# Down-projection phase: earlier preparation of the shared operand sums, deeper stream lead, moved residual loads, and a reordered final normalisation

A Trainium2 kernel in Tile, reviewed for correctness before it was run.

## The reference

~~~python
import math
import jax, jax.numpy as jnp
from jax import lax
import numpy as np
D_MODEL = 1024
BATCH = 1
SEQ = 1024
DEPTH = 1
N_DIFF_HEADS = 4
DIFF_HEAD_DIM = 64
DIFF_WIDTH = N_DIFF_HEADS * 2 * DIFF_HEAD_DIM
N_MLA_HEADS = 4
MLA_NOPE_DIM = 128
MLA_ROPE_DIM = 64
MLA_QK_DIM = MLA_NOPE_DIM + MLA_ROPE_DIM
MLA_V_DIM = 128
MLA_Q_RANK = 384
MLA_KV_RANK = 256
MLA_WIDTH = N_MLA_HEADS * MLA_V_DIM
MIX_WIDTH = DIFF_WIDTH + MLA_WIDTH
IN_WIDTH = 3 * DIFF_WIDTH + MLA_Q_RANK + MLA_KV_RANK + MLA_ROPE_DIM
IN_SPLITS = [DIFF_WIDTH, 2 * DIFF_WIDTH, 3 * DIFF_WIDTH,
             3 * DIFF_WIDTH + MLA_Q_RANK, 3 * DIFF_WIDTH + MLA_Q_RANK + MLA_KV_RANK]
D_FF = -(-8 * D_MODEL // (3 * 256)) * 256
N_MOD = 6
Q_BLOCK = 128
ROPE_THETA = 10000.0
EPS = 1e-6
kernel_name = "hybrid_diffattn_mla_adaln_block"
def rms_norm(x, g):
    xf = x.astype(jnp.float32)
    y = xf * lax.rsqrt(jnp.mean(xf * xf, axis=-1, keepdims=True) + EPS)
    return (y * g.astype(jnp.float32)).astype(x.dtype)
def apply_rope(x, cos, sin):
    half = x.shape[-1] // 2
    x1, x2 = x[..., :half], x[..., half:]
    return jnp.concatenate([x1 * cos - x2 * sin, x1 * sin + x2 * cos], axis=-1)
def _scores(q, k, start, end, scale):
    s = jnp.einsum('bqhd,bkhd->bhqk', q[:, start:end], k[:, :end],
                   preferred_element_type=jnp.float32)
    return s * scale
def diff_attention(q1, q2, k1, k2, v, lam, slopes):
    S = q1.shape[1]
    scale = DIFF_HEAD_DIM ** -0.5
    outs = []
    for start in range(0, S, Q_BLOCK):
        end = start + Q_BLOCK
        rel = jnp.arange(start, end)[:, None] - jnp.arange(end)[None, :]
        causal = rel >= 0
        alibi = -slopes[:, None, None] * rel.astype(jnp.float32)[None]
        s1 = jnp.where(causal, _scores(q1, k1, start, end, scale) + alibi, -jnp.inf)
        s2 = jnp.where(causal, _scores(q2, k2, start, end, scale) + alibi, -jnp.inf)
        p = jax.nn.softmax(s1, axis=-1) - lam * jax.nn.softmax(s2, axis=-1)
        outs.append(jnp.einsum('bhqk,bkhd->bqhd', p.astype(v.dtype), v[:, :end]))
    return jnp.concatenate(outs, axis=1)
def causal_attention(q, k, v, scale):
    S = q.shape[1]
    outs = []
    for start in range(0, S, Q_BLOCK):
        end = start + Q_BLOCK
        causal = (jnp.arange(start, end)[:, None] - jnp.arange(end)[None, :]) >= 0
        s = jnp.where(causal, _scores(q, k, start, end, scale), -jnp.inf)
        p = jax.nn.softmax(s, axis=-1)
        outs.append(jnp.einsum('bhqk,bkhd->bqhd', p.astype(v.dtype), v[:, :end]))
    return jnp.concatenate(outs, axis=1)
def hybrid_mixer(h, w_in, lq1, lk1, lq2, lk2, g_diff_out, g_q_lat, w_q_up,
                 g_kv_lat, w_kv_up, w_out, cos, sin, lambda_init):
    B, S, _ = h.shape
    proj = h @ w_in
    dq, dk, dv, q_lat, kv_lat, k_rope = jnp.split(proj, IN_SPLITS, axis=-1)
    dq = dq.reshape(B, S, N_DIFF_HEADS, 2, DIFF_HEAD_DIM)
    dk = dk.reshape(B, S, N_DIFF_HEADS, 2, DIFF_HEAD_DIM)
    dv = dv.reshape(B, S, N_DIFF_HEADS, 2 * DIFF_HEAD_DIM)
    lam = (jnp.exp(jnp.sum(lq1.astype(jnp.float32) * lk1.astype(jnp.float32)))
           - jnp.exp(jnp.sum(lq2.astype(jnp.float32) * lk2.astype(jnp.float32)))
           + lambda_init)
    slopes = 2.0 ** (-8.0 * jnp.arange(1, N_DIFF_HEADS + 1, dtype=jnp.float32) / N_DIFF_HEADS)
    o_diff = diff_attention(dq[..., 0, :], dq[..., 1, :], dk[..., 0, :], dk[..., 1, :],
                            dv, lam, slopes)
    o_diff = rms_norm(o_diff, g_diff_out) * (1.0 - lambda_init)
    q = (rms_norm(q_lat, g_q_lat) @ w_q_up).reshape(B, S, N_MLA_HEADS, MLA_QK_DIM)
    q_nope, q_pe = q[..., :MLA_NOPE_DIM], q[..., MLA_NOPE_DIM:]
    q_pe = apply_rope(q_pe, cos[:, None, :], sin[:, None, :])
    kv = (rms_norm(kv_lat, g_kv_lat) @ w_kv_up).reshape(B, S, N_MLA_HEADS, MLA_NOPE_DIM + MLA_V_DIM)
    k_nope, v = kv[..., :MLA_NOPE_DIM], kv[..., MLA_NOPE_DIM:]
    k_pe = apply_rope(k_rope, cos, sin)
    k_pe = jnp.broadcast_to(k_pe[:, :, None, :], (B, S, N_MLA_HEADS, MLA_ROPE_DIM))
    q_full = jnp.concatenate([q_nope, q_pe], axis=-1)
    k_full = jnp.concatenate([k_nope, k_pe], axis=-1)
    o_mla = causal_attention(q_full, k_full, v, MLA_QK_DIM ** -0.5)
    merged = jnp.concatenate([o_diff.reshape(B, S, DIFF_WIDTH),
                              o_mla.reshape(B, S, MLA_WIDTH)], axis=-1)
    return merged @ w_out
def swiglu(h, w_gate, w_up, w_down):
    return (jax.nn.silu(h @ w_gate) * (h @ w_up)) @ w_down
def setup_inputs(seed: int = 0) -> dict:
    key = jax.random.key(seed)
    ks = jax.random.split(key, 24)
    f32 = jnp.float32
    def w(k, fan_in, fan_out, mult=1.0):
        return jax.random.normal(k, (DEPTH, fan_in, fan_out), f32) * (fan_in ** -0.5) * mult
    def gain(k, n):
        return 1.0 + 0.1 * jax.random.normal(k, (DEPTH, n), f32)
    gate_offset = jnp.repeat(jnp.array([0.0, 0.0, 1.0, 0.0, 0.0, 1.0], f32), D_MODEL)
    return {
        "x": jax.random.normal(ks[0], (BATCH, SEQ, D_MODEL), f32),
        "c": jax.random.normal(ks[1], (BATCH, D_MODEL), f32),
        "w_ada": w(ks[2], D_MODEL, N_MOD * D_MODEL, 0.1),
        "b_ada": 0.02 * jax.random.normal(ks[3], (DEPTH, N_MOD * D_MODEL), f32) + gate_offset[None],
        "g_mix": gain(ks[4], D_MODEL),
        "w_in": w(ks[5], D_MODEL, IN_WIDTH),
        "lambda_q1": 0.1 * jax.random.normal(ks[6], (DEPTH, DIFF_HEAD_DIM), f32),
        "lambda_k1": 0.1 * jax.random.normal(ks[7], (DEPTH, DIFF_HEAD_DIM), f32),
        "lambda_q2": 0.1 * jax.random.normal(ks[8], (DEPTH, DIFF_HEAD_DIM), f32),
        "lambda_k2": 0.1 * jax.random.normal(ks[9], (DEPTH, DIFF_HEAD_DIM), f32),
        "g_diff_out": gain(ks[10], 2 * DIFF_HEAD_DIM),
        "g_q_lat": gain(ks[11], MLA_Q_RANK),
        "w_q_up": w(ks[12], MLA_Q_RANK, N_MLA_HEADS * MLA_QK_DIM),
        "g_kv_lat": gain(ks[13], MLA_KV_RANK),
        "w_kv_up": w(ks[14], MLA_KV_RANK, N_MLA_HEADS * (MLA_NOPE_DIM + MLA_V_DIM)),
        "w_out": w(ks[15], MIX_WIDTH, D_MODEL),
        "g_ffn": gain(ks[16], D_MODEL),
        "w_ffn_gate": w(ks[17], D_MODEL, D_FF),
        "w_ffn_up": w(ks[18], D_MODEL, D_FF),
        "w_ffn_down": w(ks[19], D_FF, D_MODEL),
        "g_final": 1.0 + 0.1 * jax.random.normal(ks[20], (D_MODEL,), f32),
    }
def reference(x, c, w_ada, b_ada, g_mix, w_in, lambda_q1, lambda_k1, lambda_q2, lambda_k2,
              g_diff_out, g_q_lat, w_q_up, g_kv_lat, w_kv_up, w_out, g_ffn,
              w_ffn_gate, w_ffn_up, w_ffn_down, g_final):
    S = x.shape[1]
    inv_freq = ROPE_THETA ** (-jnp.arange(0, MLA_ROPE_DIM, 2, dtype=jnp.float32) / MLA_ROPE_DIM)
    ang = jnp.arange(S, dtype=jnp.float32)[:, None] * inv_freq[None, :]
    cos = jnp.cos(ang).astype(x.dtype)
    sin = jnp.sin(ang).astype(x.dtype)
    c_act = jax.nn.silu(c)
    for l in range(DEPTH):
        lambda_init = 0.8 - 0.6 * math.exp(-0.3 * l)
        mod = c_act @ w_ada[l] + b_ada[l]
        sh_a, sc_a, g_a, sh_f, sc_f, g_f = jnp.split(mod[:, None, :], N_MOD, axis=-1)
        h = rms_norm(x, g_mix[l]) * (1.0 + sc_a) + sh_a
        x = x + g_a * hybrid_mixer(h, w_in[l], lambda_q1[l], lambda_k1[l], lambda_q2[l],
                                   lambda_k2[l], g_diff_out[l], g_q_lat[l], w_q_up[l],
                                   g_kv_lat[l], w_kv_up[l], w_out[l], cos, sin, lambda_init)
        h = rms_norm(x, g_ffn[l]) * (1.0 + sc_f) + sh_f
        x = x + g_f * swiglu(h, w_ffn_gate[l], w_ffn_up[l], w_ffn_down[l])
    return rms_norm(x, g_final)
_drawn_inputs = setup_inputs
def setup_inputs(seed=0):
    import zlib
    import numpy as np
    out = dict(_drawn_inputs(seed))
    spreads = {}
    factors = {'lambda_q1': 200.0,
     'lambda_k2': 200.0,
     'g_q_lat': 6.939,
     'g_kv_lat': 4.117,
     'lambda_k1': 8.0}
    for name, (base, spread) in spreads.items():
        noise = np.random.default_rng([zlib.crc32(name.encode()), seed]).standard_normal(out[name].shape)
        drawn = base * np.exp(spread * noise) if base else spread * noise
        out[name] = __import__('jax').numpy.asarray(drawn.astype(out[name].dtype))
    for name, factor in factors.items():
        out[name] = (out[name] * factor).astype(out[name].dtype)
    return out
~~~

## The kernel before

This version passed the check below.

Parts that the change does not touch are left out, as marked.

~~~python
from contextlib import ExitStack
import numpy as np
import concourse.bass as bass
import concourse.tile as tile
from concourse import mybir
F32 = mybir.dt.float32
F32R = mybir.dt.float32r
AF = mybir.ActivationFunctionType
ALU = mybir.AluOpType
P = 128
S = 1024
D = 1024
KT = 8
NF = 22
EPS = 1e-6
SLOPES = [0.25, 0.0625, 0.015625, 0.00390625]
MLA_SCALE = 192 ** -0.5
NBUF = 49
LT = 4
PD = 1
DSP = 2
ALLOW = [(0, 'rope'), (12, ('qup', 2)), (25, None)]
SPILL = 'gpsimd'
DS = 4
ND = 2
LA = 5
PUMP = (1, 1)
LC = 1
KEEP = [(n, (0, b)) for n in ("qn", "kn", "qp") for b in range(2)]
LEAD = 2
COMB = lambda h, i: i < 5 or i%2
ND0 = 3
WOE = [('vector', 'gpsimd', None), ('vector', 'gpsimd', None), ('vector', 'gpsimd', None), ('vector', 'gpsimd', None), ('gpsimd', 'vector', None), ('gpsimd', 'vector', None), ('gpsimd', 'vector', None), ('gpsimd', 'vector', None)]
WOL = {-9: 0, -8: 1, -7: 2, -3: 3, 2: 5, 4: 7}
WOD = {1: [0], 3: [1], 5: [2]}
AL = {6: 0, 7: 2}
FILL0 = (1, 1, 1, 1)
LEAD2 = 4
GSP = 'gpsimd'
AHEAD = 4
DN = 4
LV = 2
NFILL = 20
GQ = 18
GK = 3
LA0 = 2
QRE = 'gpsimd'
ORD0 = [(1, 1), (0, 1), (0, 2), (1, 2), (0, 2), (0, 0), (0, 0), (0, 0), (1, 0), (1, 0), (1, 0), (1, 0)]
IT0 = (0, 4, 1, 2, 3, 5, 6, 7)
NLATE = 1
DLEAD = 3
class Stream:
    def __init__(self, ahead):
        self.items = []
        self.index = {}
        self.d = 0
        self.p = 0
        self.ahead = ahead
        self.end = 0
    def allow(self, name=None):
        self.end = len(self.items) if name is None else self.index[name] + 1
    def add(self, name, dma, prep):
        self.index[name] = len(self.items)
        self.items.append((dma, prep))
    def load(self, n=1):
        for _ in range(n):
            if self.d < len(self.items):
                self.items[self.d][0]()
                self.d += 1
    def pump(self, n=1):
        for _ in range(n):
            if self.p >= self.end:
                return
            while self.d <= self.p:
                self.load()
            self.items[self.p][1]()
            self.p += 1
            while self.d < min(self.p + self.ahead, self.end):
                self.load()
    def need(self, name):
        self.end = max(self.end, self.index[name] + 1)
        while self.p <= self.index[name]:
            self.pump()
def emit(ctx, tc, a, out, dbg=None, rec=None):
    nc = rec or tc.nc
    con = ctx.enter_context(tc.tile_pool(name="con", bufs=1))
    sp = ctx.enter_context(tc.tile_pool(name="sp", bufs=1))
    sm = ctx.enter_context(tc.tile_pool(name="sm", bufs=1))
    pp = ctx.enter_context(tc.tile_pool(name="pp", bufs=1, space=bass.MemoryType.PSUM))
    dr = ctx.enter_context(tc.tile_pool(name="dr", bufs=1, space=bass.MemoryType.DRAM))
# ... lines 91 to 94 left out
    def slot(shape, dt, name):
# ... lines 96 to 98 left out
        return sp.tile([P] + list(shape), dt, name=n, tag="s", bufs=NBUF)
    def psd():
        return pp.tile([P, 2, 512], F32, name=nm("psd"), tag="d", bufs=ND)
    def psb():
        return pp.tile([P, 512], F32, name=nm("psb"), tag="b", bufs=8 - 2 * ND)
    def small(w, name, bufs=6):
        return sm.tile([P, w], F32, name=nm(name), tag=name, bufs=bufs)
    def f(ap):
        return ap.bitcast(F32)
    ld = nc.sync.dma_start
    mm = nc.tensor.matmul
    pin = tc.keep_in_program_order
    sd = getattr(nc, SPILL).dma_start
    deferred = []
    def defer(n, fn):
        deferred.append([n, fn])
    def tick():
        for e in deferred:
# ... lines 117 to 125 left out
    def pn(ins):
        if pinned[0]:
            pin(ins)
    def sub(eng, o, x, y):
        pn(eng.tensor_tensor(out=o, in0=x, in1=y, op=ALU.subtract))
    def split(raw, hi, lo, eng=None, heng=None):
        if heng is None:
            pn(nc.scalar.copy(hi, raw))
        else:
            pn(heng.tensor_copy(hi, raw))
        sub(eng or nc.vector, lo, raw, f(hi))
    vecs = slot([1024], F32, "vecs")
    ld(out=vecs[:78, 0:128], in_=a["vecs"])
    ident = con.tile([P, P], F32, name="ident")
    nc.scalar.dma_start(out=ident, in_=a["ident"])
    ones = con.tile([P, P], F32, name="ones")
    nc.vector.memset(ones, 1.0)
    mhalf = con.tile([P, 8], F32, name="mhalf")
    nc.vector.memset(mhalf, -0.5)
    warm = con.tile([P, 1], F32, name="warm")
    nc.scalar.activation(warm, ones[:, 0:1], AF.Silu)
    V = con.tile([P, 78], F32, name="V")
    V1 = con.tile([P, 48], F32, name="V1")
    cact = con.tile([P, 8], F32, name="cact")
    acol = con.tile([P, 2, 8], F32, name="acol")
    fcol = con.tile([P, 2, 8], F32, name="fcol")
    g08 = con.tile([P, 1], F32, name="g08")
    rsd = con.tile([P, 4, 8], F32, name="rsd")
    rs1 = con.tile([P, 4, 8], F32, name="rs1")
    neglam = con.tile([P, 1], F32, name="neglam")
    ssall = con.tile([P, 8, 2], F32, name="ssall")
    xr = {}
    def load_x(t):
        xr[t] = slot([1024], F32, "x")
        pn(ld(out=xr[t], in_=a["x"][t * P:(t + 1) * P, :]))
    wz = slot([1024], F32R, "wz")
    pn(nc.vector.tensor_copy(wz[:, 0:512], ones[:, 0:1].to_broadcast([P, 512])))
# ... lines 163 to 176 left out
    def b1col(sec, j):
        return V1[:, 8 * sec + j:8 * sec + j + 1]
    def rstd_of(ss, n, w=1, out_=None):
        r = out_ if out_ is not None else small(w, "rstd")
        pn(nc.gpsimd.tensor_scalar(out=r, in0=ss, scalar1=1.0 / n, scalar2=EPS, op0=ALU.mult, op1=ALU.add))
        pn(nc.gpsimd.tensor_tensor(out=r, in0=r, in1=mhalf[:, 0:w], op=ALU.pow))
        return r
    W = {}
    CHUNKS = {0: 1, 1: 1, 2: 2, 4: 2, 6: 2}
    adar = {}
    adac = {}
    def load_ada(k, q):
# ... lines 189 to 191 left out
        adar[k, q] = slot([per, 256 * n], F32, "ada")
        pn(ld(out=adar[k, q], in_=src[:, q * per:(q + 1) * per, :]))
    def ada_kt(k, kt):
        n = CHUNKS[k]
        per = 4 // n
        return adar[k, kt // per][:, kt % per, :]
    def ada_sum(k, kts, sb=False):
# ... lines 199 to 201 left out
        e = adac[k]
        if not sb and e[0] is None:
            e[0] = psb()
        for kt in kts:
# ... lines 206 to 218 left out
    def ada_cols(k):
        n = CHUNKS[k]
        ps, acc, _ = adac.pop(k)
        for s in range(2 * n):
            pn(mm(ps[:, s:s + 1], lhsT=acc[:, s * 128:(s + 1) * 128], rhs=ones[:, 0:1], start=True, stop=True))
        sc = ps[:, 0:2 * n].rearrange("p (k s) -> p s k", s=2)
        return lambda: acol_of(k, n, sc[:, 0, :], sc[:, 1, :])
    raws = {}
    def witem(st, name, src, shape, eng=None, split_=None, view=None):
        def dma():
            raws[name] = slot(shape, F32, "raw")
            ld(out=raws[name], in_=src)
        def prep():
            hi = slot(shape, F32R, "whi")
            lo = slot(shape, F32R, "wlo")
            split(raws[name], hi, lo, eng)
            W[name] = (hi, lo)
            del raws[name]
        st.add(name, dma, prep)
    st = Stream(5)
    win = a["w_in"]
    raww = {}
    def load_w(k):
        raww[k] = slot([1024], F32, "raw")
        pn(ld(out=raww[k], in_=win[k * P:(k + 1) * P, 0:1024]))
    def whi(k, eng=None):
        W["s0", k] = (slot([1024], F32R, "whi"), slot([1024], F32R, "wlo"))
# ... lines 246 to 249 left out
    def wlo(k):
        hi, lo = W["s0", k]
        sub(nc.gpsimd, lo, raww.pop(k), f(hi))
    for t in range(4):
        load_x(t)
# ... lines 255 to 268 left out
    def ada_items(sec, done):
        its = []
        for kt in range(8):
            def dma(kt=kt):
                raws[("ad", sec, kt)] = slot([1024], F32, "adr")
                ld(out=raws[("ad", sec, kt)], in_=a["w_ada"][kt * P:(kt + 1) * P, sec * 1024:(sec + 1) * 1024])
            def prep(kt=kt):
                src = raws.pop(("ad", sec, kt))
                c = cact[:, kt:kt + 1]
                if kt == 0:
# ... lines 279 to 283 left out
                if kt == 7:
                    acc = accs.pop(sec)
                    defer(3, lambda: done(acc))
            its.append((("ad", sec, kt), dma, prep))
        return its
    gbc = {}
    def row_bc(sec):
        def dma():
            raws[("gb", sec)] = slot([1024], F32, "gbr")
            ld(out=raws[("gb", sec)], in_=a["b_ada"][0:1, sec * 1024:(sec + 1) * 1024].to_broadcast([P, 1024]))
        def done(acc):
# ... lines 295 to 365 left out
    def scratch(name, shape):
        scr[name] = dr.tile(shape, F32, name="scr_" + name)
# ... lines 368 to 373 left out
    scratch("qp", [2, 2, P, 2, 512])
    def evac(ps, scale, hi, lo):
        if scale == 1.0:
            nc.scalar.copy(hi, ps)
# ... lines 378 to 381 left out
    def evac_qk(ps, m, hf):
        E = slot([2, 512], F32R, "E")
# ... lines 384 to 456 left out
    def g1_0(k, z):
        if z == 0 and k < 7:
            h_T(0, k + 1)
        if z == 1 and k == 0:
            ada_sum(2, range(2))
            ada_cols(1)()
# ... lines 463 to 465 left out
            for j in (2, 3):
                whi(j)
                wlo(j)
        if z == 1 and k in (1, 3, 5):
            n = k + 3
            if n < 8:
# ... lines 472 to 476 left out
            if n < 8:
                ada_sum(n, range(3, 6))
        if z == 1 and k in (2, 4, 6):
            h_split(0, k + 1)
            n = k + 2
            if n < 8:
                ada_sum(n, range(6, 8))
                for j in (n, n + 1):
                    whi(j)
                    wlo(j)
        if k == 6 and z == 1:
            st.ahead = 5
            st.allow(("ad", 2, 3))
# ... lines 490 to 523 left out
    KB = {}
    lat = {}
    def lat_q(t):
        d = psb()
        for k in range(8):
            A = [z[:, (t % 4) * 128:(t % 4 + 1) * 128] for z in h_op(t // 4, k)]
            mm3(d[:, 0:384], A, [z[:, k % 2, :] for z in W["lq", k // 2]], k == 0, k == 7)
        n = slot([384], F32, "latq")
        ss = small(1, "ssq")
        nc.scalar.activation(n, d[:, 0:384], AF.Square, accum_out=ss)
        nc.scalar.activation(n, d[:, 0:384], AF.Copy, scale=rstd_of(ss, 384))
        lat["q", t] = n
    def lat_k(t):
        d = psb()
        for k in range(8):
            A = [z[:, (t % 4) * 128:(t % 4 + 1) * 128] for z in h_op(t // 4, k)]
            mm3(d[:, 0:320], A, [z[:, k % 3, :] for z in W["lk", k // 3]], k == 0, k == 7)
        n = slot([640], F32, "latk")
        ss = small(1, "ssk")
        nc.scalar.activation(n[:, 0:256], d[:, 0:256], AF.Square, accum_out=ss)
        rk = rstd_of(ss, 256)
        cs = raws["rope"][:, t, 0, :]
        sn = raws["rope"][:, t, 1, :]
        x = n[:, 512:576]
        nc.scalar.copy(x, d[:, 256:320])
# ... lines 549 to 556 left out
    def lat_T(kind, hf):
        dst, n, col = (ql, 3, 72) if kind == "q" else (kvl, 2, 75)
        pair = None
        for c in range(3):
# ... lines 561 to 570 left out
            if c < n:
                gcol = V[:, col + c:col + c + 1]
                nc.scalar.activation(hi, ps, AF.Copy, scale=gcol)
                nc.vector.scalar_tensor_tensor(out=lo, in0=ps, scalar=gcol, in1=f(hi), op0=ALU.mult, op1=ALU.subtract)
                dst[hf, c] = (hi, lo)
            else:
# ... lines 577 to 579 left out
    def evac_E(ps, scale, name, idx):
        E = slot([2, 512], F32R, "E")
        evac(ps, scale, E[:, 0, :], E[:, 1, :])
        if (name, idx) in KEEP:
            op[(name,) + idx] = E
# ... lines 585 to 597 left out
    def up_qpe(hf):
        for tt in range(4):
# ... lines 600 to 602 left out
            for k in range(3):
                A = [z[:, tt * 128:(tt + 1) * 128] for z in ql[hf, k]]
                B = [z.rearrange("p (h c) -> p h c", c=192)[:, :, 128:192] for z in W["qup", k]]
# ... lines 606 to 608 left out
            x = o.rearrange("p (h c) -> p h c", c=64)
            cs = raws["rope"][:, t, 0, :].unsqueeze(1).to_broadcast([P, 4, 64])
            sn = raws["rope"][:, t, 1, :]
            t1, t2 = n[:, 0, 0], n[:, 0, 1]
            nc.vector.tensor_tensor(out=t1, in0=x, in1=cs, op=ALU.mult)
# ... lines 614 to 621 left out
    def up_qpe_T(hf):
        for hp in range(2):
            E = slot([2, 512], F32R, "qp")
            for b in range(2):
                d = psb()
                for tt in range(4):
                    nc.tensor.transpose(d[:, tt * 128:(tt + 1) * 128],
                                        qr[hf, tt][:, hp * 2 + b].rearrange("p u c -> p (u c)"), ident)
                nc.scalar.activation(E[:, b, :], d, AF.Copy, scale=-1.0)
                nc.vector.scalar_tensor_tensor(out=E[64:128, b, :], in0=d[64:128], scalar=-1.0, in1=f(E[64:128, b, :]),
                                               op0=ALU.mult, op1=ALU.subtract)
            if ("qp", (hp, hf)) in KEEP:
                op["qp", hp, hf] = E
# ... lines 635 to 637 left out
    def up_v(hf, tt):
        d = psb()
        for k in range(2):
            A = [z[:, tt * 128:(tt + 1) * 128] for z in kvl[hf, k]]
            B = [z.rearrange("p (h c) -> p h c", c=256)[:, :, 128:256] for z in W["kvup", k]]
# ... lines 643 to 645 left out
    tabs = con.tile([P, 2, 1024], F32, name="tabs")
    pin(ld(out=tabs, in_=a["tabs"]))
    lam = slot([256], F32, "lam")
    ld(out=lam, in_=a["lam"].to_broadcast([P, 256]))
    lsum = small(2, "lsum")
    lj = slot([64], F32, "lj")
    for u in range(2):
        nc.vector.tensor_tensor_reduce(out=lj, in0=lam[:, u * 128:u * 128 + 64], in1=lam[:, u * 128 + 64:u * 128 + 128],
                                       op0=ALU.mult, op1=ALU.add, scale=1.0, scalar=0.0, accum_out=lsum[:, u:u + 1])
    nc.scalar.activation(lsum, lsum, AF.Exp)
    nc.vector.tensor_tensor(out=neglam, in0=lsum[:, 0:1], in1=lsum[:, 1:2], op=ALU.subtract)
    nc.vector.tensor_scalar(out=neglam, in0=neglam, scalar1=-1.0, scalar2=-0.2, op0=ALU.mult, op1=ALU.add)
    st2 = Stream(2)
    def row_item(key, src, sec, eng=nc.gpsimd, leng=None, heng=None):
        def dma():
            raws[key] = slot([1024], F32, "raw")
            ld(out=raws[key], in_=src)
        def prep():
            r = raws.pop(key)
            hi = slot([1024], F32R, "dhi")
            lo = slot([1024], F32R, "dlo")
            eng.tensor_tensor(out=r, in0=r, in1=gbc[sec], op=ALU.mult)
            split(r, hi, lo, leng, heng)
            W[key] = (hi, lo)
        st2.add(key, dma, prep)
    scratch("g", [NF, P, 1024])
    LO, HI = slice(0, 512), slice(512, 1024)
    stt = {}
    def dn_item(i, c):
        key = ("dn", i, c)
        ga = scr["g"][2 * c:2 * c + 2]
        wa = a["w_down"][2 * c * P:(2 * c + 2) * P, :].rearrange("(f p) n -> f p n", p=P)
        g0, g1, w0, w1 = ga[0], ga[1], wa[0], wa[1]
        def dma():
            r = slot([2, 512], F32, "raw")
            q = None
            if i in "57":
                q = slot([2, 512], F32, "raw")
                if i == "5":
                    ld(out=r, in_=ga[:, :, HI].rearrange("f p t -> p f t"))
                    ld(out=q, in_=w0.rearrange("p (f n) -> p f n", f=2))
                else:
                    ld(out=r, in_=g0.rearrange("p (f n) -> p f n", f=2))
                    ld(out=q, in_=wa[:, :, HI].rearrange("f p t -> p f t"))
            else:
                x, y = {"1": (g0[:, LO], w0[:, LO]), "2": (g1[:, LO], w1[:, LO]), "6": (g0[:, LO], w1[:, HI]),
                        "3": (g1[:, LO], w1[:, HI]), "4": (g1[:, HI], w1[:, LO])}[i]
                ld(out=r[:, 0, :], in_=x)
                ld(out=r[:, 1, :], in_=y)
            raws[key] = (r, q)
        def prep():
            r, q = raws.pop(key)
            v = nc.vector
            if i == "5":
                z = stt[c] = slot([2, 512], F32, "stt")
                v.tensor_tensor(out=z[:, 0, :], in0=r[:, 0, :], in1=r[:, 1, :], op=ALU.add)
                sub(v, z[:, 1, :], q[:, 1, :], q[:, 0, :])
                r = z
            elif i == "6":
                z = stt[c]
                sub(v, z[:, 0, :], z[:, 0, :], r[:, 0, :])
                sub(v, z[:, 1, :], r[:, 1, :], z[:, 1, :])
                r = z
            elif i == "7":
                sub(v, r[:, 0, :], r[:, 0, :], r[:, 1, :])
                sub(v, r[:, 1, :], q[:, 1, :], q[:, 0, :])
            elif i == "3":
                sub(v, r[:, 0, :], r[:, 0, :], stt[c][:, 0, :])
            elif i == "4":
                sub(v, r[:, 1, :], stt.pop(c)[:, 1, :], r[:, 1, :])
            hi = slot([2, 512], F32R, "dhi")
            lo = slot([2, 512], F32R, "dlo")
            split(r, hi, lo)
            W[key] = (hi, lo)
        st2.add(key, dma, prep)
    for k in range(8):
        row_item(("wo", k), a["w_out"][k * P:(k + 1) * P, :], 2, *(e and getattr(nc, e) for e in WOE[k]))
    def ops_items(kind, c):
        key = (kind, c)
        def raw(u):
            def dma():
                raws[key, u] = slot([8, 128], F32, "raw")
                ld(out=raws[key, u], in_=a["w_" + kind][2 * c + u])
            return dma
        def pair(name, src):
            n = src.shape[1]
            hi = slot([n, 128], F32R, "whi")
            lo = slot([n, 128], F32R, "wlo")
            split(src, hi, lo)
            for z in range(n // 4):
                W[name[z], c, kind] = (hi[:, 4 * z:4 * z + 4, :], lo[:, 4 * z:4 * z + 4, :])
        def first():
            pair("12", raws[key, 0])
        def sums():
            r1, r2 = raws[key, 0], raws[key, 1]
            s = slot([8, 128], F32, "ssum")
            t = slot([8, 128], F32, "ssum")
            add = nc.gpsimd.tensor_tensor
            add(out=s[:, 0:4, :], in0=r2[:, 0:4, :], in1=r2[:, 4:8, :], op=ALU.add)
            sub(nc.gpsimd, s[:, 4:8, :], s[:, 0:4, :], r1[:, 0:4, :])
            pair("56", s)
            sub(nc.gpsimd, t[:, 0:4, :], r1[:, 0:4, :], r2[:, 0:4, :])
            sub(nc.gpsimd, t[:, 4:8, :], r1[:, 4:8, :], s[:, 4:8, :])
            raws[key, 2] = t
        def third():
            pair("73", raws.pop((key, 2)))
        def fourth():
            raws.pop((key, 0))
            r = raws.pop((key, 1))
            w = slot([8, 128], F32R, "w4")
            split(r[:, 4:8, :], w[:, 0:4, :], w[:, 4:8, :])
            W["4", c, kind] = (w[:, 0:4, :], w[:, 4:8, :])
        none = lambda: None
        return [(("A",) + key, raw(0), first), (("S",) + key, raw(1), sums), (("T",) + key, none, third),
                (("D",) + key, none, fourth)]
    NP = NF // 2
    KINDS = ("gate", "up")
    late_ada = row_bc(5)
    for c in range(NP):
        its = [it for kind in KINDS for it in ops_items(kind, c)]
        for z in IT0 if c == 0 else range(8):
            st2.add(*its[z])
        if c >= 1:
            for _ in range(2):
                if late_ada:
                    st2.add(*late_ada.pop(0))
    ORDER = "1256734"
    for i in ORDER:
        for c in range(NP):
            dn_item(i, c)
    def load_t(key, src):
        t = slot([2, 512], F32R, "op")
        if key[0] in ("A", "Q", "K"):
            for u in range(2):
                l = {"A": 0, "Q": 1, "K": u}[key[0]]
                ld(out=f(t[u * 64:(u + 1) * 64]), in_=src[l].rearrange("(m r) t -> r m t", m=2))
        else:
            ld(out=f(t), in_=src)
        op[key] = t
    def loads_of(kind, h, hf):
        r = []
        if kind == "D":
            r.append(lambda: load_t(("A", h, hf), scr["q"][h, hf]))
            for b in range(hf + 1):
                r.append(lambda b=b: load_t(("K", h, b), scr["k"][h, b]))
            r.insert(1, lambda: load_t(("Q", h, hf), scr["q"][h, hf]))
            for b in range(hf + 1):
                r.append(lambda b=b: load_t(("DV", h, b), scr["dv"][h, b].rearrange("p l t d -> p l (t d)")))
        else:
            if h % 2 == 0 and ("qp", (h // 2, hf)) not in KEEP:
                r.append(lambda: load_t(("qp", h // 2, hf), scr["qp"][h // 2, hf]))
            for n in ("qn", "kn"):
                if (n, (h, hf)) not in KEEP:
                    r.append(lambda n=n: load_t((n, h, hf), scr[n][h, hf]))
            r.append(lambda: load_t(("MV", h, hf), scr["mv"][h, hf].rearrange("p l t d -> p l (t d)")))
        return r
    MG = {}
    su = {}
    PT = {}
    def softmax_in(n, src, L, tab, scale, st_, m):
        s, nb, rs = st_["s"][m], st_["nb"], st_["rs"]
        nc.vector.tensor_tensor_reduce(out=s, in0=src, in1=tab, op0=ALU.add, op1=ALU.min, scale=scale, scalar=3.0e38,
                                       accum_out=nb[:, m:m + 1])
        nc.scalar.activation(s, s, AF.Exp, bias=nb[:, m:m + 1], scale=-1.0, accum_out=rs[:, m:m + 1])
    def score_parts(n, unit):
        kind, h, i = unit
        L = 128 * (i + 1)
        hq, qo = i // 4, (i % 4) * 128
        w = 2 if kind == "D" else 1
        e = {"L": L, "nb": small(w, "nb"), "rs": small(w, "rs"), "rr": small(w, "rr")}
        su[n] = e
        if kind == "D":
# ... lines 818 to 850 left out
    def mid(n, unit):
        e = su[n]
        kind, h, i = unit
        nc.vector.reciprocal(e["rr"], e["rs"])
        if kind == "D":
            nc.vector.tensor_scalar(out=e["nb"][:, 0:1], in0=e["rs"][:, 0:1], scalar1=e["rr"][:, 1:2], scalar2=neglam,
                                    op0=ALU.mult, op1=ALU.mult)
            nc.gpsimd.tensor_copy(rs1[:, h, i:i + 1], e["rr"][:, 0:1])
# ... lines 859 to 871 left out
    def t_parts(n, unit):
# ... lines 873 to 875 left out
        for g in range(i // 4 + 1):
            def part(g=g):
# ... lines 878 to 891 left out
                nc.scalar.copy(hi, src)
                sub(nc.vector, lo, src, f(hi))
            r.append(part)
        return r
    def pv(kind, h, j):
# ... lines 897 to 914 left out
        o = o_[:, 0:256]
        sq = slot([256], F32, "sq")
        nc.scalar.activation(hi, o, AF.Copy, scale=g08)
        nc.vector.scalar_tensor_tensor(out=lo, in0=o, scalar=g08, in1=f(hi), op0=ALU.mult, op1=ALU.subtract)
        nc.scalar.activation(sq, o, AF.Square)
        def norm():
            o = psb()
            for u in range(2):
                mm(o[:, 256 + u:257 + u], lhsT=sq[:, u * 128:(u + 1) * 128], rhs=ones[:, 0:1], start=True, stop=True)
            r = rsd[:, h, 2 * j:2 * j + 2]
            r1 = rs1[:, h, 2 * j:2 * j + 2]
# ... lines 926 to 953 left out
    for z, u in enumerate(ms):
        while len(ds) > 0 and (nds - len(ds)) * DSP <= z:
            units.append(ds.pop(0))
        units.append(u)
    units += ds
    NU = len(units)
    NS = NU + LT + 2
# ... lines 961 to 967 left out
    def step(n, LA):
        k = 0
        while loads and (loads[0][0] <= n or (k < 2 and loads[0][0] <= n + LA)):
            loads.pop(0)[1]()
            k += 1
        sc = score_parts(n, units[n]) if n < NU else []
        tp = t_parts(n - LT, units[n - LT]) if LT <= n < NU + LT else []
        for z in range(2):
            if z < len(tp):
                tp[z]()
            if z == 0 and 1 <= n < NU + 1:
                mid(n - 1, units[n - 1])
            if z < len(sc):
# ... lines 981 to 983 left out
        if LT + 1 <= n < NU + LT + 1:
            kind, h, i = units[n - LT - 1]
            if i % 2 == 1:
                pv(kind, h, i // 2)
            su.pop(n - LT - 1)
        tick()
    x1 = {}
    xn = {}
    h2 = {}
    def heads(o, hds, n, t):
        hf, c0 = t // 4, (t % 4) * 128
        for z, hd in enumerate(hds):
            L_ = [MG[hd, hf][:, l, c0:c0 + 128] for l in range(2)]
            mm3(o, L_, [y[:, n * 512:(n + 1) * 512] for y in W["wo", hd]], z == 0, z == len(hds) - 1)
    def wout_d(t):
        r = x1[t] = slot([1024], F32, "x1")
        ld(out=r, in_=a["x"][t * P:(t + 1) * P, :])
        for hd in range(4):
            for n in range(2):
# ... lines 1003 to 1007 left out
    for t in range(8):
        d = psb()
        for k in range(8):
            A = [z[:, (t % 4) * 128:(t % 4 + 1) * 128] for z in h_op(t // 4, k)]
# ... lines 1012 to 1044 left out
    n0 = done
    for z, (cost, fn) in enumerate(fill):
        fn()
        for q, name in ALLOW:
            if z == q:
# ... lines 1050 to 1071 left out
    def wout_m(t):
        r = x1[t]
        d = psd()
        for n in range(2):
            heads(d[:, n, :], range(4, 8), n, t)
        nc.vector.tensor_tensor(out=r, in0=d.rearrange("p a b -> p (a b)"), in1=r, op=ALU.add)
    scratch("x1", [8, P, 1024])
    def norm2(t):
        n = xn[t] = slot([1024], F32, "xn")
        ss = small(1, "ss")
        nc.scalar.activation(n, x1[t], AF.Square, accum_out=ss)
        nc.vector.tensor_scalar(out=n, in0=x1[t], scalar1=rstd_of(ss, D), scalar2=None, op0=ALU.mult)
        sd(out=scr["x1"][t], in_=x1.pop(t))
    A = {}
    sa = {}
    def act(h, z, jp):
        s = sa[h, z, jp] = slot([2, 512], F32, "ht")
        for j in range(2):
            k = 4 * z + 2 * jp + j
            ps = psb()
            for t in range(4):
                nc.tensor.transpose(ps[:, t * 128:(t + 1) * 128], xn[h * 4 + t][:, k * 128:(k + 1) * 128], ident)
            nc.scalar.activation(s[:, j, :], ps, AF.Identity, scale=fcol[:, 0, k:k + 1], bias=fcol[:, 1, k:k + 1])
    def aop(n, jp, src):
        hi, lo = A[n, jp] = (slot([2, 512], F32R, "ah"), slot([2, 512], F32R, "al"))
# ... lines 1097 to 1100 left out
    def act_ps(z, jp):
        d = psd()
        for j in range(2):
            k = 4 * z + 2 * jp + j
            for t in range(4):
                nc.tensor.transpose(d[:, j, t * 128:(t + 1) * 128], xn[4 + t][:, k * 128:(k + 1) * 128], ident)
            nc.scalar.activation(d[:, j, :], d[:, j, :], AF.Identity, scale=fcol[:, 0, k:k + 1], bias=fcol[:, 1, k:k + 1])
        return d
    def half1(jp):
# ... lines 1110 to 1113 left out
        sa["7", jp] = a12
        sub(nc.vector, a11, a12, a11)
        sub(nc.vector, t2, a22, a11)
        aop("6", jp, t2)
        if jp:
            aop("5", jp, a11)
        sub(nc.vector, a12, a22, a12)
        aop("3", jp, a22)
        sub(nc.gpsimd, a21, a21, t2)
        if not jp:
            aop("5", jp, a11)
        sa["4", jp] = a21
    def rest(n, jp):
        aop(n, jp, sa[n, jp])
    def ahead(name, lead=LEAD):
        z = min(st2.index[name] + lead, len(st2.items) - 1)
        st2.ahead = AHEAD
        st2.end = max(st2.end, min(z + 1 + AHEAD, len(st2.items)))
# ... lines 1132 to 1134 left out
    def more(n):
        for _ in range(n):
            if fill:
                fill.pop(0)()
    for t in range(8):
        if t >= ND0:
# ... lines 1141 to 1150 left out
    for k in range(8):
        W.pop(("wo", k))
    fill = [lambda: half1(0), lambda: half1(1)] + [lambda n=n, jp=jp: rest(n, jp) for n in "74" for jp in range(2)]
    def product(n, c, kind):
        o = psb()
        w, x = W[n, c, kind], A[n, 0] + A[n, 1]
        for l, r in ((0, 0), (1, 0), (0, 1)):
            for k in range(4):
                mm(o, lhsT=w[l][:, k, :], rhs=x[2 * (k // 2) + r][:, k % 2, :], start=(l + r == 0 and k == 0), stop=(r == 1 and k == 3))
        del W[n, c, kind]
        return o
    def gu(c, kind, res):
# ... lines 1163 to 1165 left out
        C = [slot([2, 512], F32, "cf") for _ in range(2)]
# ... lines 1167 to 1206 left out
    A.clear()
    gbc["fin"] = slot([1024], F32, "gfin")
    ld(out=gbc["fin"], in_=a["g_final"].to_broadcast([P, 1024]))
    gf, gfin = gbc[5], gbc["fin"]
    uw = [slot([2, 512], F32, "uw") for _ in range(4)]
    u = [uw[t // 2][:, t % 2, :] for t in range(4)]
    w = [uw[2 + t // 2][:, t % 2, :] for t in range(4)]
    ssq = {}
    osl = {}
    pend = []
    vtt = nc.vector.tensor_tensor
    def load_x1(t):
        x1[t] = slot([1024], F32, "x1")
        ld(out=x1[t], in_=scr["x1"][t])
    def gated(o, t, half):
        r = x1[t][:, half]
        vtt(out=o, in0=o, in1=gf[:, half], op=ALU.mult)
        vtt(out=r, in0=o, in1=r, op=ALU.add)
    def sq(t, half, n):
        if t not in osl:
            osl[t] = slot([1024], F32, "o")
            ssq[t] = ssall[:, t, :]
        nc.scalar.activation(osl[t][:, half], x1[t][:, half], AF.Square, accum_out=ssq[t][:, n:n + 1])
    def evac_dn(i, o, t):
        if i == "1":
            nc.scalar.copy(u[t], o)
        elif i == "2":
            vtt(out=o, in0=o, in1=u[t], op=ALU.add)
            gated(o, t, LO)
        elif i == "5":
            nc.scalar.copy(w[t], o)
        elif i == "6":
            vtt(out=u[t], in0=o, in1=u[t], op=ALU.add)
            vtt(out=w[t], in0=w[t], in1=u[t], op=ALU.add)
        elif i == "7":
            vtt(out=u[t], in0=o, in1=u[t], op=ALU.add)
            vtt(out=o, in0=o, in1=w[t], op=ALU.add)
            gated(o, 4 + t, HI)
            sq(4 + t, HI, 1)
        elif i == "3":
            vtt(out=o, in0=o, in1=w[t], op=ALU.add)
            gated(o, t, HI)
            sq(t, slice(0, 1024), 0)
            rs = rstd_of(ssq[t][:, 0:1], D)
            def scale():
                nc.vector.scalar_tensor_tensor(out=osl[t], in0=x1[t], scalar=rs, in1=gfin, op0=ALU.mult, op1=ALU.mult)
                ld(out=out[t * P:(t + 1) * P, :], in_=osl.pop(t))
                x1.pop(t)
            pend.append(scale)
    def base21(t):
        r = x1[4 + t][:, LO]
        vtt(out=u[t], in0=u[t], in1=gf[:, LO], op=ALU.mult)
        vtt(out=r, in0=u[t], in1=r, op=ALU.add)
        rh = x1[4 + t][:, HI]
        nc.gpsimd.tensor_tensor(out=rh, in0=rh, in1=gfin[:, HI], op=ALU.mult)
    def last21(o, t):
        t4 = 4 + t
        r = x1[t4]
        vtt(out=o, in0=o, in1=gf[:, LO], op=ALU.mult)
        sub(nc.vector, r[:, LO], r[:, LO], o)
        sq(t4, LO, 0)
        ss = ssq[t4]
        vtt(out=ss[:, 0:1], in0=ss[:, 0:1], in1=ss[:, 1:2], op=ALU.add)
        rs = rstd_of(ss[:, 0:1], D)
        nc.scalar.activation(osl[t4][:, HI], r[:, HI], AF.Copy, scale=rs)
        nc.vector.scalar_tensor_tensor(out=osl[t4][:, LO], in0=r[:, LO], scalar=rs, in1=gfin[:, LO], op0=ALU.mult, op1=ALU.mult)
        for half in (HI, LO):
            ld(out=out[t4 * P:(t4 + 1) * P, half], in_=osl[t4][:, half])
    for n, i in enumerate(ORDER):
        if n % 2:
            e = [psd() for _ in range(2)]
            o = [e[t // 2][:, t % 2, :] for t in range(4)]
        else:
            o = [psb() for _ in range(4)]
        TL = 7 if i == "4" else NP
        seq = [(c, t) for c in range(TL) for t in range(4)] + [(c, t) for t in range(4) for c in range(TL, NP)]
        for c, t in seq:
            if t == 0:
                ahead(("dn", i, c), DLEAD)
                if i in "17" and c in (2, 4, 6, 8):
                    load_x1((c - 2) // 2 + (0 if i == "1" else 4))
            hi, lo = W["dn", i, c]
            tt = slice(t * 128, (t + 1) * 128)
            mm(o[t], lhsT=hi[:, 0, tt], rhs=hi[:, 1, :], start=c == 0, stop=False)
            mm(o[t], lhsT=hi[:, 0, tt], rhs=lo[:, 1, :], start=False, stop=False)
            mm(o[t], lhsT=lo[:, 0, tt], rhs=hi[:, 1, :], start=False, stop=c == NP - 1)
            if t == 3:
                del W["dn", i, c]
                for _ in range(2 if i == "4" else 1):
                    if pend:
                        pend.pop(0)()
            if i == "4" and c == NP - 1:
                last21(o[t], t)
        if i != "4":
            pend += [lambda i=i, z=z, t=t: evac_dn(i, z, t) for t, z in enumerate(o)]
        if i == "3":
            pend += [lambda t=t: base21(t) for t in range(4)]
    assert not pend
_INS = ["x", "vecs", "ident", "ada_a", "ada_b", "w_ada", "b_ada", "w_in", "rope", "w_q_up", "w_kv_up", "tabs", "lam", "w_out",
        "w_gate", "w_up", "w_down", "g_final"]
def layout(inputs):
    g = {n: np.asarray(v) for n, v in inputs.items()}
    r = {}
    r["x"] = g["x"][0]
    r["vecs"] = np.concatenate([g["c"][0].reshape(8, 128), g["b_ada"][0].reshape(48, 128), g["g_mix"][0].reshape(8, 128),
                                g["g_ffn"][0].reshape(8, 128), g["g_q_lat"][0].reshape(3, 128),
                                g["g_kv_lat"][0].reshape(2, 128), g["g_diff_out"][0].reshape(1, 128)])
    r["ident"] = np.eye(128, dtype=np.float32)
    wa = g["w_ada"][0]
    sec = wa.reshape(8, 128, 6, 8, 128)
    cols = np.stack([sec[:, :, 1], sec[:, :, 0]], 3).transpose(2, 1, 0, 3, 4).reshape(8, 128, 8, 256)
    r["ada_a"] = cols[:2]
    r["ada_b"] = cols[2:].reshape(3, 2, 128, 8, 256).transpose(0, 2, 3, 1, 4).reshape(3, 128, 8, 512)
    r["w_ada"] = wa
# ... lines 1321 to 1338 left out
def kernel(**inputs):
# ... lines 1340 to 1343 left out
    for n, v in layout(inputs).items():
        arrays[f"in_{n}_dram"] = v
        a[n] = nc.dram_tensor(f"in_{n}_dram", v.shape, mybir.dt.from_np(v.dtype), kind="ExternalInput").ap()
    out = nc.dram_tensor("out_0_dram", (S, D), F32, kind="ExternalOutput").ap()
# ... lines 1348 to 1352 left out
~~~

## The change

The change keeps the down-projection products fed. The loads and sums behind product "5" become separate "s" items: six are spread through products "1" and "2", and the other five stand just before their "5" items. `DLEAD` grows from 3 to 5, and the `x1` reloads move to products "2" and "6". In the last product, each row tile's gating, subtraction and square are pinned ahead of the previous tile's normalise-and-store work, so that the Vector and Scalar engines do not stall on the reciprocal-root chain.

~~~diff
--- before.py
+++ after.py
@@ -47,9 +47,10 @@
 QRE = 'gpsimd'
 ORD0 = [(1, 1), (0, 1), (0, 2), (1, 2), (0, 2), (0, 0), (0, 0), (0, 0), (1, 0), (1, 0), (1, 0), (1, 0)]
 IT0 = (0, 4, 1, 2, 3, 5, 6, 7)
 NLATE = 1
-DLEAD = 3
+DLEAD = 5
+EARLY = [("1", 4), ("1", 7), ("1", 10), ("2", 2), ("2", 5), ("2", 8)]
 class Stream:
     def __init__(self, ahead):
         self.items = []
         self.index = {}
@@ -676,13 +677,15 @@
         ga = scr["g"][2 * c:2 * c + 2]
         wa = a["w_down"][2 * c * P:(2 * c + 2) * P, :].rearrange("(f p) n -> f p n", p=P)
         g0, g1, w0, w1 = ga[0], ga[1], wa[0], wa[1]
         def dma():
+            if i == "5":
+                return
             r = slot([2, 512], F32, "raw")
             q = None
-            if i in "57":
+            if i in "s7":
                 q = slot([2, 512], F32, "raw")
-                if i == "5":
+                if i == "s":
                     ld(out=r, in_=ga[:, :, HI].rearrange("f p t -> p f t"))
                     ld(out=q, in_=w0.rearrange("p (f n) -> p f n", f=2))
                 else:
                     ld(out=r, in_=g0.rearrange("p (f n) -> p f n", f=2))
@@ -693,15 +696,17 @@
                 ld(out=r[:, 0, :], in_=x)
                 ld(out=r[:, 1, :], in_=y)
             raws[key] = (r, q)
         def prep():
-            r, q = raws.pop(key)
+            r, q = raws.pop(key, (None, None))
             v = nc.vector
-            if i == "5":
+            if i == "s":
                 z = stt[c] = slot([2, 512], F32, "stt")
                 v.tensor_tensor(out=z[:, 0, :], in0=r[:, 0, :], in1=r[:, 1, :], op=ALU.add)
                 sub(v, z[:, 1, :], q[:, 1, :], q[:, 0, :])
-                r = z
+                return
+            elif i == "5":
+                r = stt[c]
             elif i == "6":
                 z = stt[c]
                 sub(v, z[:, 0, :], z[:, 0, :], r[:, 0, :])
                 sub(v, z[:, 1, :], r[:, 1, :], z[:, 1, :])
@@ -771,9 +776,13 @@
                     st2.add(*late_ada.pop(0))
     ORDER = "1256734"
     for i in ORDER:
         for c in range(NP):
+            if i == "5" and c >= 6:
+                dn_item("s", c)
             dn_item(i, c)
+            if (i, c) in EARLY:
+                dn_item("s", EARLY.index((i, c)))
     def load_t(key, src):
         t = slot([2, 512], F32R, "op")
         if key[0] in ("A", "Q", "K"):
             for u in range(2):
@@ -1260,19 +1269,23 @@
         rh = x1[4 + t][:, HI]
         nc.gpsimd.tensor_tensor(out=rh, in0=rh, in1=gfin[:, HI], op=ALU.mult)
     def last21(o, t):
         t4 = 4 + t
-        r = x1[t4]
-        vtt(out=o, in0=o, in1=gf[:, LO], op=ALU.mult)
-        sub(nc.vector, r[:, LO], r[:, LO], o)
-        sq(t4, LO, 0)
-        ss = ssq[t4]
-        vtt(out=ss[:, 0:1], in0=ss[:, 0:1], in1=ss[:, 1:2], op=ALU.add)
-        rs = rstd_of(ss[:, 0:1], D)
-        nc.scalar.activation(osl[t4][:, HI], r[:, HI], AF.Copy, scale=rs)
-        nc.vector.scalar_tensor_tensor(out=osl[t4][:, LO], in0=r[:, LO], scalar=rs, in1=gfin[:, LO], op0=ALU.mult, op1=ALU.mult)
-        for half in (HI, LO):
-            ld(out=out[t4 * P:(t4 + 1) * P, half], in_=osl[t4][:, half])
+        r, ss = x1[t4], ssq[t4]
+        pin(vtt(out=o, in0=o, in1=gf[:, LO], op=ALU.mult))
+        pin(vtt(out=r[:, LO], in0=r[:, LO], in1=o, op=ALU.subtract))
+        pin(nc.scalar.activation(osl[t4][:, LO], r[:, LO], AF.Square, accum_out=ss[:, 0:1]))
+        for fn in tail:
+            fn()
+        def rest():
+            pin(vtt(out=ss[:, 0:1], in0=ss[:, 0:1], in1=ss[:, 1:2], op=ALU.add))
+            rs = rstd_of(ss[:, 0:1], D)
+            pin(nc.scalar.activation(osl[t4][:, HI], r[:, HI], AF.Copy, scale=rs))
+            pin(nc.vector.scalar_tensor_tensor(out=osl[t4][:, LO], in0=r[:, LO], scalar=rs, in1=gfin[:, LO], op0=ALU.mult, op1=ALU.mult))
+            for half in (HI, LO):
+                ld(out=out[t4 * P:(t4 + 1) * P, half], in_=osl[t4][:, half])
+        tail[:] = [rest]
+    tail = []
     for n, i in enumerate(ORDER):
         if n % 2:
             e = [psd() for _ in range(2)]
             o = [e[t // 2][:, t % 2, :] for t in range(4)]
@@ -1282,10 +1295,10 @@
         seq = [(c, t) for c in range(TL) for t in range(4)] + [(c, t) for t in range(4) for c in range(TL, NP)]
         for c, t in seq:
             if t == 0:
                 ahead(("dn", i, c), DLEAD)
-                if i in "17" and c in (2, 4, 6, 8):
-                    load_x1((c - 2) // 2 + (0 if i == "1" else 4))
+                if i in "26" and c in (2, 4, 6, 8):
+                    load_x1((c - 2) // 2 + (0 if i == "2" else 4))
             hi, lo = W["dn", i, c]
             tt = slice(t * 128, (t + 1) * 128)
             mm(o[t], lhsT=hi[:, 0, tt], rhs=hi[:, 1, :], start=c == 0, stop=False)
             mm(o[t], lhsT=hi[:, 0, tt], rhs=lo[:, 1, :], start=False, stop=False)
~~~

## The check

The check is the build for the chip, then a run in the instruction-level simulator with its race detector on. The run must end, and the outputs must be finite and agree with the reference within bounds. The ways it can end:

A. it passes
B. a data race: two accesses to the same memory (SBUF, PSUM or DRAM) that nothing orders, a PSUM bank conflict among them
C. a semaphore race: a wait that different increments can meet, or an increment or clear that is not ordered with a wait and can change what the wait sees
D. deadlock or hang: instructions wait on each other for ever, whether the build finds the cycle, the simulator stops, or the run times out
E. NaN or inf turns up in an output or on the way
F. wrong values: finite, but they differ from the reference by more than the check allows
G. a read of memory that was never written or still holds another tile's data, or an access out of bounds
H. the build refuses the kernel: no space, an operand or instruction that the hardware rules do not allow, or a check of the builder such as low-precision accumulation
I. the chip stops the program with an error

## The review, before the run

**Split of item "5".** The "s" item issues the same two loads the old "5" did: `ga[:, :, HI]` and `w0`. It builds `stt[c]` with the same add and subtract. Item "5" now loads nothing, pops a default `(None, None)`, takes `r = stt[c]` and splits it.

`EARLY.index((i, c))` gives c = 0..5, and `if i == "5" and c >= 6` covers 6..10. Every `stt[c]` is therefore made once, before its "5". Item "6" overwrites `stt[c]` in place only after the split in "5" has read it, and Tile orders that pair. The early loads read `scr["g"]` for c ≤ 5, which the gate/up phase has written by then.

**Slots (49).** In "7" the live tiles in program order are:
- 11 `stt`
- 8 `x1`
- 4 `uw`
- 2 for `gf` and `gfin`
- 12 for six prepared hi/lo pairs
- 8 for four two-slot raws ahead

The sum is 45. In "3" the raws fall to 4 and four `osl` appear, again 45. In "4" the `stt` tiles drain as the other `osl` arrive.

During "2" the count rises to the low thirties at most. At the end of gate/up, the lookahead may hold one more raw, because "s" uses two. The omitted `gu` lines prevent an exact count there, so a small deadlock risk remains.

**x1 reloads.** Tiles 0..3 load in "2" and are first used by `evac_dn("2")`, which runs from `pend` during "5". Tiles 4..7 load in "6" and are first used by `evac_dn("7")` during "3". Both are in time.

**PSUM.** Product "4" has even index 6, so it uses the four `psb` banks, one per `o[t]`. Each group starts at c == 0 and stops at c == 10. `last21` multiplies `o` in place after the stop. Tile orders this, and the bank use is unchanged.

**Pending work.** "3" leaves four evacuations and four `base21` calls, and the evacuations add four `scale` calls, so 12 in all. The seven c steps of "4" before the first `last21` pop up to 14. `base21` therefore precedes `last21`, and `assert not pend` holds.

**Pins.** The new pins follow emission order, so they add no cycle by themselves. `ssq[t4]` and `osl[t4]` already exist from `sq(4 + t, HI, 1)`.

**The deferred tail deserves the least trust.** `last21` runs `for fn in tail: fn()` and then stores its own closure with `tail[:] = [rest]`. Tracing the four calls:
- t = 0 runs nothing and leaves rest0.
- t = 1 runs rest0 and leaves rest1.
- t = 2 runs rest1 and leaves rest2.
- t = 3 runs rest2 and leaves rest3.

Each call is made when `c == NP - 1`, so t = 3 is the last iteration of the last product. After the loop comes only `assert not pend`. That assertion does not look at `tail`, and no line there runs the remaining closure.

rest3 holds the final scale and both `ld(out=out[t4 * P:(t4 + 1) * P, half], ...)` stores for t4 = 7. Output rows 896..1023 are never written. No other code writes them: `scale` in `evac_dn("3")` stores t = 0..3, and rest0..rest2 store tiles 4..6.

Nothing in the build needs these stores. `osl[7]` only keeps the scratch result of Square, which is legal. No instruction reads the missing rows, so there is no race and no uninitialised read inside the kernel. The simulator fills unwritten memory with NaN, so one eighth of the output is NaN and the finiteness test fails. Were the output buffer zeroed instead, the same fault would appear as wrong values.

Chances: A 2%, B 1%, C 1%, D 5%, E 76%, F 9%, G 4%, H 1%, I 1%.

Forecast: E

## The result

The version produced NaN or inf.

~~~text
output 0 (1, 1024, 1024): relative error nan (under 2e-2 is asked for); farthest at (0, 896, 0): nan for -0.06332989037036896; 131072 of 1048576 elements are not finite
~~~

## The repair

A later version passed the same check. Against the failing version:

~~~diff
--- before.py
+++ after.py
@@ -1308,19 +1308,20 @@
                 for _ in range(2 if i == "4" else 1):
                     if pend:
                         pend.pop(0)()
             if i == "4" and c == NP - 1:
                 last21(o[t], t)
         if i != "4":
             pend += [lambda i=i, z=z, t=t: evac_dn(i, z, t) for t, z in enumerate(o)]
         if i == "3":
             pend += [lambda t=t: base21(t) for t in range(4)]
-    assert not pend
+    for fn in tail:
+        fn()
 _INS = ["x", "vecs", "ident", "ada_a", "ada_b", "w_ada", "b_ada", "w_in", "rope", "w_q_up", "w_kv_up", "tabs", "lam", "w_out",
         "w_gate", "w_up", "w_down", "g_final"]
 def layout(inputs):
     g = {n: np.asarray(v) for n, v in inputs.items()}
     r = {}
     r["x"] = g["x"][0]
     r["vecs"] = np.concatenate([g["c"][0].reshape(8, 128), g["b_ada"][0].reshape(48, 128), g["g_mix"][0].reshape(8, 128),
                                 g["g_ffn"][0].reshape(8, 128), g["g_q_lat"][0].reshape(3, 128),
                                 g["g_kv_lat"][0].reshape(2, 128), g["g_diff_out"][0].reshape(1, 128)])
~~~

## Why

The cause is a one-place delay with no flush. The old `last21` did all its work when called, ending with `ld(out=out[t4 * P:(t4 + 1) * P, half], in_=osl[t4][:, half])`. The new one moves the root-mean-square chain, the two scalings and that store into an inner function `rest`. Each call, after its own gating, subtraction and square, runs what the previous call left, `for fn in tail:`, and then leaves its own with `tail[:] = [rest]`.

In product "4", `TL` is 7 and the second part of `seq` goes through t = 0, 1, 2, 3 with c from 7 to 10. The condition `if i == "4" and c == NP - 1:` is met once per t, so `last21` is called four times:
- t = 0 runs nothing and leaves the closure for t4 = 4.
- t = 1 stores tile 4 and leaves tile 5.
- t = 2 stores tile 5 and leaves tile 6.
- t = 3 stores tile 6 and leaves tile 7.

"4" is the last letter of `ORDER`, so no fifth call follows. After the loop stands only `assert not pend`. That assertion tests the other list, `pend`, so it passes while `tail` still holds a function.

A Python closure that is never called emits no instructions. The reciprocal-root chain, the scalings and both stores for t4 = 7 are therefore missing from the program.

Rows 7 × 128 = 896 to 1023 of `out` are never written. The simulator fills unwritten memory with NaN, and the comparison reads it there. The message fits exactly: 131072 is 128 rows × 1024 columns, and the farthest point is (0, 896, 0), the first element of tile 7. The non-finite count is the size of that one tile, so the other seven tiles came out finite.

No arithmetic made the NaN. The data for tile 7 is in `x1[7]` and the first half of its work was emitted. Only its last stage and its stores are absent.

In the repair, the lines that matter are the two added after the product loop, `for fn in tail:` and `fn()`. They run the one closure left in `tail`, which emits the missing chain and both stores. Each `rest` closes over the locals of its own `last21` call, so the late call still uses t4 = 7. This is a cure: the missing instructions now exist, and the repaired version passed the same check.

Dropping `assert not pend` has nothing to do with the fault. The assertion held in the failing version, since the kernel was built and run. Keeping it would also have been possible (not run). A matching assertion that `tail` is empty would need the flush to clear the list as well, since `for fn in tail:` leaves the closure in it.

The failing run gives a relative error of nan, so by itself it says nothing about the accuracy of the seven finite tiles. The repaired run does: the rest of the change, with its "s" items, `DLEAD = 5` and moved `x1` loads, is unaltered there and passed. How close the slot count comes to 49 is not shown.

## On a chip

Yes, it would do harm: the stores for rows 896 to 1023 are not in the program, so those rows would hold whatever the output buffer held before, which may be finite and look plausible. This rests on the code; nothing shown says what a chip's output buffer holds before a run, and no such run was made.

## The review in hindsight

The review was right. What decided it was tracing `last21` call by call: "t = 3 runs rest2 and leaves rest3", followed by the look past the loop, where it found that `assert not pend` "does not look at `tail`". It then turned the missing store into rows 896 to 1023 and one eighth of the output, which is the 131072 elements in the message.

It also separated E from F on the right ground, the NaN fill of unwritten memory, and from G by noting that no instruction inside the kernel reads those rows.

The slot count was left open where `gu` is not printed, and 5% was kept for a deadlock. The run reached the output comparison, so none occurred.

## What to carry to other kernels

When work done at once becomes work held back by one trip, count the calls and the executions: N calls that each run the previous one's remainder execute only N − 1 remainders, and the last remainder must still be run, as by a flush after the loop. Check that any closing assertion names the new list and not only an older one. For each output tile, find the emitted store; a store inside a closure that is never called raises no error at build, and here it showed only as NaN in exactly one tile.
